# Hybrid SSD and mLSTM layer step with convolutional feed-forward block

A Trainium2 kernel in Tile, and a series of changes to it. Each change is traced through the code, then its result is given.

The kernel takes 512 prompt tokens and 8 samples of 4 tokens as 544 columns, with channels on the partitions. `gemm` streams weight blocks through `load_w`, which splits each into a high and a low F32R part, takes activations split the same way, and sums three products per block in PSUM banks from the rotating `mm` and `ps` tags. `ssd_pair` walks the prompt in eight 64-token chunks and carries the state in `hv`, `mlstm_head` uses four 128-token chunks, and `ssd_samples` and `mlstm_samples` handle the sample columns. Selector matmuls against small row tiles such as `eHL`, `mHL` and `wHL` broadcast per-head rows to all partitions. The framework orders the engines by tile dependencies, and tags with fixed `bufs` recycle the slots.

## The inputs

The reference program's inputs, by name, type and shape:

~~~text
x_prompt: float32 [1, 512, 1024]
x_sample: float32 [8, 4, 1024]
state_ssd: float32 [1, 8, 16, 64, 64]
state_ssd_conv: float32 [1, 8, 3, 1280]
state_mlstm_c: float32 [1, 8, 4, 256, 256]
state_mlstm_n: float32 [1, 8, 4, 256]
state_mlstm_m: float32 [1, 8, 4]
state_ffn_conv: float32 [1, 8, 2, 5632]
w_in: float32 [1, 1024, 8472]
ssd_conv_w: float32 [1, 4, 1280]
ssd_conv_b: float32 [1, 1280]
ssd_dt_bias: float32 [1, 16]
ssd_a_log: float32 [1, 16]
ssd_d: float32 [1, 16]
ssd_norm_w: float32 [1, 1024]
mlstm_gate_b: float32 [1, 8]
mlstm_norm_w: float32 [1, 1024]
w_branch_a: float32 [1, 1024, 1024]
w_branch_b: float32 [1, 1024, 1024]
w_out: float32 [1, 1024, 1024]
ln1_g: float32 [1, 1024]
ln1_b: float32 [1, 1024]
ffn_w_up: float32 [1, 1024, 5632]
ffn_conv_w: float32 [1, 3, 5632]
ffn_conv_b: float32 [1, 5632]
ffn_w_down: float32 [1, 2816, 1024]
ln2_g: float32 [1, 1024]
ln2_b: float32 [1, 1024]
~~~

## The kernel

This version passes the check below. Parts that the changes do not touch are left out, as marked.

~~~python
from contextlib import ExitStack, contextmanager
import concourse.bass as bass
import concourse.tile as tile
from concourse import mybir
from concourse._compat import with_exitstack
F32 = mybir.dt.float32
F32R = mybir.dt.float32r
BF16 = mybir.dt.bfloat16
AF = mybir.ActivationFunctionType
ALU = mybir.AluOpType
PSUM = bass.MemoryType.PSUM
T = 544
TP = 512
HF = ((0, 272), (272, 544))
NB = 8
DFF = 2816
NF = DFF // 128
ALPHA = 2.0 ** 0.25
EPS = 1e-5
BIG = 2.0 ** 100
_P = {}
_n = 0
# ... lines 23 to 29 left out
NPRM = _n
_C = {}
# ... lines 32 to 39 left out
NCON = _n
@with_exitstack
def hybrid_step(ctx: ExitStack, tc: tile.TileContext, h):
    nc = tc.nc
    V, S, G, PE = nc.vector, nc.scalar, nc.gpsimd, nc.tensor
    con = ctx.enter_context(tc.tile_pool(name="con", bufs=1))
    wp = ctx.enter_context(tc.tile_pool(name="wp", bufs=2))
    kt = ctx.enter_context(tc.tile_pool(name="kt", bufs=1))
    pmm = ctx.enter_context(tc.tile_pool(name="pmm", bufs=4, space=PSUM))
    pms = ctx.enter_context(tc.tile_pool(name="pms", bufs=4, space=PSUM))
    def xt(name, dt=F32R):
        return kt.tile([128, T], dt, tag="x", name=name, bufs=16)
    def yt(shape, name, dt=F32):
        return kt.tile(shape, dt, tag="y", name=name, bufs=32)
    def qt(shape, name, dt=F32):
        return kt.tile(shape, dt, tag="q", name=name, bufs=12)
    def mm_ps(name="mm"):
        return pmm.tile([128, 512], F32, tag="mm", name=name)
    def ps(name="ps"):
        return pms.tile([128, 512], F32, tag="ps", name=name)
    def split(hi, lo, src, scale=None):
        if scale is None:
            S.copy(hi, src)
            V.tensor_sub(lo, src, hi.bitcast(F32))
        else:
            S.activation(hi, src, AF.Copy, scale=scale)
            V.scalar_tensor_tensor(lo, src, scale, hi.bitcast(F32), ALU.mult, ALU.subtract)
    def w_tiles():
        raw = wp.tile([128, 1024], F32, tag="raw", name="wraw", bufs=3)
        wh = wp.tile([128, 1024], F32R, tag="wh", name="wh", bufs=2)
        wl = wp.tile([128, 1024], F32R, tag="wl", name="wl", bufs=2)
        return raw, wh, wl
    side = []
    def aside(pieces, rate=1):
        side.append((pieces, rate))
    def load_w(src, n=1024, share=False):
        with tc.high_priority(offset=1000000):
            out = load_w_(src, n, share)
        for _ in range(side[0][1] if side else 0):
            if next(side[0][0], None) is None:
                side.pop(0)
                break
        return out
    def flush():
        while side:
            for _ in side.pop(0)[0]:
                pass
    @contextmanager
    def behind_weights():
        with tc.issue_after(last_split[0].ins), tc.issue_after(last_split[1].ins):
            yield
    last_split = [None, None]
    def load_w_(src, n, share):
        raw, wh, wl = w_tiles()
        nc.sync.dma_start(out=raw[:, :n], in_=src)
        last_split[0] = S.copy(wh[:, :n], raw[:, :n])
        m = 768 if share else n
        last_split[1] = V.tensor_sub(wl[:, :m], raw[:, :m], wh[:, :m].bitcast(F32))
        if m < n:
            G.tensor_sub(wl[:, m:n], raw[:, m:n], wh[:, m:n].bitcast(F32))
        return wh, wl
    def gemm_k(psl, w0, w1, x, first, last, halves=(0, 1)):
        xh, xl = x
        for p, hf in zip(psl, halves):
            a, b = HF[hf]
            PE.matmul(p[:, :272], w0, xh[:, a:b], start=first, stop=False)
            PE.matmul(p[:, :272], w0, xl[:, a:b], start=False, stop=False)
        for p, hf in zip(psl, halves):
            a, b = HF[hf]
            PE.matmul(p[:, :272], w1, xh[:, a:b], start=False, stop=last)
    def gemm(srcs, X, halves=(0, 1), share=False, bank=None):
        if not isinstance(srcs, list):
            srcs = [(srcs, 8)]
        psl = [(bank or mm_ps)() for _ in halves]
        kk = 0
        for src, nk in srcs:
            wh, wl = load_w(src, nk * 128, share)
            for k in range(nk):
                c = slice(k * 128, k * 128 + 128)
                gemm_k(psl, wh[:, c], wl[:, c], X[kk], kk == 0, kk == len(X) - 1, halves)
                kk += 1
        return psl
    epsc = con.tile([128, 4], F32, name="epsc")
# ... lines 123 to 131 left out
    X = []
    psf = [[mm_ps(), mm_ps()] for _ in range(2)] + [[ps(), ps()] for _ in range(2)]
    prm = con.tile([128, NPRM], F32, name="prm")
    cst = con.tile([128, NCON], F32, name="cst")
# ... lines 136 to 161 left out
    def P(name, i=None, n=1):
        a, b = _P[name]
        return prm[:, a:b] if i is None else prm[:, a + i : a + i + n]
    def C(name):
        a, b = _C[name]
        return cst[:, a:b]
    ident = C("ident")
    sela = con.tile([128, 16], F32R, name="sela")
    V.tensor_copy(sela, C("sela"))
    selw = con.tile([128, 4], F32R, name="selw")
    V.tensor_copy(selw, C("selm"))
    selm = con.tile([128, 4], F32R, name="selm")
    V.tensor_scalar(selm, C("selm"), -1.0, None, ALU.mult)
    identb = con.tile([128, 128], BF16, name="identb")
    V.tensor_copy(identb, ident)
    mneg32 = con.tile([128, 16, 32], BF16, name="mneg32")
# ... lines 178 to 183 left out
    OFF = dict(z=0, xs=8, q=15, k=23, v=31, o=39, ga=47, gb=55)
    mixp = ExitStack()
    big = mixp.enter_context(tc.tile_pool(name="big", bufs=1))
    work = mixp.enter_context(tc.tile_pool(name="work", bufs=1))
    def w2(shape, name, dt=F32):
        return work.tile(shape, dt, tag="w2", name=name, bufs=5)
    def w4(shape, name, dt=F32):
        return work.tile(shape, dt, tag="w4", name=name, bufs=3)
    def vmt(shape, name, dt=F32):
        return work.tile(shape, dt, tag="vm", name=name, bufs=1)
    def tiny(shape, name, dt=F32):
        return work.tile(shape, dt, tag="tiny", name=name, bufs=6)
    tm = big.tile([128, 5, 128], F32, name="tm")
    mHL = big.tile([128, T], F32R, name="mHL")
    wHL = big.tile([128, T], F32R, name="wHL")
    wcb = big.tile([128, 4, 12], F32, name="wcb")
    wse = big.tile([32, 4], F32, name="wse")
    dend = big.tile([32, 16], F32, name="dend")
    mo = big.tile([36, 9], F32, name="mo")
    smp = big.tile([128, 24, 32], F32, name="smp")
    def hl(dst, src, a):
        n = a.stop - a.start
        G.memset(dst.bitcast(F32), 0.0)
        S.copy(dst[0:n], src[a])
        (V if a.start else G).tensor_sub(dst[32 : 32 + n], src[a], dst[0:n].bitcast(F32))
    R = slice(32, 36)
    def row(n, name):
        return qt([n, T], name)
    rmask = row(36, "rmask")
    nc.scalar.dma_start(out=rmask, in_=h["rmask"])
    u = row(68, "u")
    for p, (a, b) in zip(psf[0], HF):
# ... lines 216 to 230 left out
    V.tensor_add(sp, w_, lw)
    rt = row(128, "rt")
    G.memset(rt, 0.0)
    V.tensor_copy(rt[0:16], sp[0:16])
    arow = tiny([16, 1], "arow")
    S.activation(arow, P("arow")[0:16], AF.Exp)
    dtar = ea
    V.tensor_scalar(dtar[0:16], sp[0:16], arow, -1.0, ALU.mult, ALU.mult)
    acs = row(16, "acs")
    V.tensor_tensor_scan(acs, rmask[0:16], dtar[0:16], 0.0, ALU.mult, ALU.add)
    ecs = row(16, "ecs")
    S.activation(ecs, acs, AF.Exp)
    V.tensor_copy(rt[64:80], acs)
    aHL = qt([128, 288], "aHL", F32R)
    G.memset(aHL.bitcast(F32), 0.0)
    ah = qt([16, T], "ah", F32R)
    S.copy(ah, acs)
    for r in range(2):
        o = aHL[:, 0:256].rearrange("p (c t) -> p c t", c=4)
        hi, fu = (
            x[:, 0:512].rearrange("p (c r t) -> p c r t", c=4, r=2)[:, :, r] for x in (ah.bitcast(F32), acs)
        )
        G.tensor_copy(o[64 * r : 64 * r + 16], hi)
        G.tensor_sub(o[64 * r + 32 : 64 * r + 48], fu, hi)
    G.tensor_copy(aHL[0:16, 256:288], ah[:, 512:544].bitcast(F32))
    G.tensor_sub(aHL[32:48, 256:288], acs[:, 512:544], ah[:, 512:544].bitcast(F32))
    aS = aHL[:, 256:288]
    eHL = qt([128, T], "eHL", F32R)
    hl(eHL, ecs, slice(0, 16))
    lf, bcu, gr = ea, w_, u
    V.tensor_scalar(lf[R], sp[R], -1.0, None, ALU.mult)
    V.tensor_tensor_scan(bcu[R], rmask[R], lf[R], 0.0, ALU.mult, ALU.add)
    V.tensor_copy(gr[R], u[64:68])
    V.tensor_sub(gr[R], gr[R], bcu[R])
    V.tensor_copy(rt[R], gr[R])
    V.tensor_copy(z0[R, 128:512:128], bcu[R, 127:511:128])
    V.memset(z0[R, 512:544:4], -BIG)
# ... lines 268 to 270 left out
    V.tensor_tensor_scan(mrow[R], z0[R], gr[R], 0.0, ALU.add, ALU.max)
    hl(mHL, mrow, R)
    V.tensor_add(mt[R], bcu[R], mrow[R])
    V.tensor_scalar(mp[R, 0:128], mrow[R, 0:128], -1.0, None, ALU.mult)
# ... lines 275 to 284 left out
    S.activation(wi[R], mp[R], AF.Exp)
    hl(wHL, wi, R)
    S.activation(rt[96:100], mt[R], AF.Exp, scale=-1.0)
    V.tensor_copy(mo[R, 0:1], mt[R, 511:512])
    V.tensor_copy(mo[R, 1:9], mt[R, 515:544:4])
# ... lines 290 to 300 left out
    V.tensor_sub(
        ws[R].rearrange("p (c t) -> p c t", c=8),
        rt[R, 512:544].rearrange("p (c t) -> p c t", c=8),
        mrow[R, 515:544:4].unsqueeze(2).to_broadcast([4, 8, 4]),
    )
# ... lines 306 to 367 left out
    SM = slice(512, 544)
# ... lines 369 to 386 left out
    def ssd_pair(j):
        px = ps("px")
        for c in range(4):
            PE.transpose(px[:, c * 128 : c * 128 + 128], xs[j][:, c * 128 : c * 128 + 128], ident)
        xdt = w2([128, 4, 2, 64], "xdt")
        V.tensor_mul(
# ... lines 393 to 396 left out
        S.copy(
            sel, C("selb")[:, 6 * j : 6 * j + 6].rearrange("p (z m) -> p z m", z=3).unsqueeze(3).to_broadcast(
                [128, 3, 2, 64])
        )
# ... lines 401 to 403 left out
        for i in range(2):
            PE.matmul(
                pl[:, 256 * i : 256 * i + 256], sel[:, i], aHL[:, 0:256], start=True, stop=True
            )
        ld = yt([128, 2, 4, 64], "ld")
# ... lines 409 to 417 left out
        pe_ = ps("pe")
        PE.matmul(pe_, sel[:, 2], eHL[:, 0:512], start=True, stop=True)
        ch = yt([128, 512], "ch")
        V.tensor_mul(ch[:, 64:512], pe_[:, 64:512], ct[:, 64:512])
        cd = tiny([128, 8], "cd")
        V.tensor_copy(cd, pe_[:, 63:512:64])
        pst = [ps("pst") for _ in range(2)]
        for c in range(4):
            for r in range(2):
                for i in range(2):
                    PE.matmul(
                        pst[r][gps[i], c * 64 : c * 64 + 64], btok[gps[r], c, gps[i]], xdw[gps[r], c, i],
                        start=True, stop=True,
                    )
        hv = w2([128, 8, 64], "hv")
        V.tensor_copy(hv[:, 0], pst[0][:, 0:64])
        for k in range(1, 8):
            o = (k // 2) * 64
            V.scalar_tensor_tensor(
                hv[:, k], hv[:, k - 1], cd[:, k : k + 1], pst[k % 2][:, o : o + 64], ALU.mult, ALU.add
            )
        nc.gpsimd.dma_start(out=h["o_hp"][:, j], in_=hv[:, 7])
        py = [ps("py") for _ in range(2)]
        for c in range(4):
            for r in range(2):
                for i in range(2):
                    PE.matmul(
                        py[r][gps[i], c * 64 : c * 64 + 64], xdt[gps[r], c, i], ld[gps[r], i, c],
                        start=True, stop=True,
                    )
        po = ps("po")
        for k in range(1, 8):
            tk = slice(k * 64, k * 64 + 64)
            for i in range(2):
                PE.matmul(po[gps[i], tk], hv[gps[i], k - 1], ch[gps[i], tk], start=True, stop=True)
        x4 = xs[j][:, 0:512].rearrange("p (c r t) -> p c r t", c=4, r=2)
        for r in range(2):
            V.scalar_tensor_tensor(
                x4[:, :, r], x4[:, :, r], P("dd", j), py[r][:, 0:256].rearrange("p (c t) -> p c t", c=4),
                ALU.mult, ALU.add,
            )
        V.tensor_add(xs[j][:, 64:512], xs[j][:, 64:512], po[:, 64:512])
    for j in range(8):
        ssd_pair(j)
    def ssd_samples():
        h0 = []
        for b in range(8):
            t_ = yt([128, 8, 64], "h0")
            nc.sync.dma_start(out=t_, in_=h["h0"][b])
            h0.append(t_)
        btk = tiny([32, 128], "btk")
        pb0, pb1 = ps("pb0"), ps("pb1")
        PE.transpose(pb0[0:32, 0:128], bt[:, SM], ident)
        for g in range(2):
            PE.matmul((pb0, pb1)[g][0:32, 128:160], bt[gps[g], SM], ct[gps[g], SM], start=True, stop=True)
        S.copy(btk, pb0[0:32, 0:128])
        cb_ = tiny([32, 2, 32], "cbs")
        for g in range(2):
            V.tensor_mul(cb_[:, g], (pb0, pb1)[g][0:32, 128:160], C("tri32")[0:32])
        xdt = w4([32, 8, 2, 64], "xdts")
        for q in range(2):
            px = ps("px")
            for j in range(4):
                PE.transpose(px[0:32, j * 128 : j * 128 + 128], xs[4 * q + j][:, SM], ident)
            for i in range(2):
                V.tensor_mul(
                    xdt[:, 4 * q : 4 * q + 4, i],
                    px[0:32].rearrange("p (j i e) -> p j i e", j=4, i=2)[:, :, i],
                    tm[0:32, 4, 8 * i + 4 * q : 8 * i + 4 * q + 4].unsqueeze(2).to_broadcast([32, 4, 64]),
                )
        acm = yt([128, 16, 32], "acm", F32R)
        V.tensor_mul(
            acm, aS.bitcast(F32).unsqueeze(1).to_broadcast([128, 16, 32]),
            sela.bitcast(F32).unsqueeze(2).to_broadcast([128, 16, 32]),
        )
        sd = yt([128, 16, 32], "sd", F32R)
        V.tensor_scalar(
            sd, sela.bitcast(F32).unsqueeze(2).to_broadcast([128, 16, 32]), -1.0, None, ALU.mult
        )
        on = yt([128, 128], "on", F32R)
        V.tensor_copy(on, C("ones"))
        am = yt([128, 128], "am", F32R)
        G.memset(am.bitcast(F32), 0.0)
        V.tensor_copy(am[:, 0:32], aS.bitcast(F32))
        pl = ps("pl")
        p3 = pl.rearrange("p (h t) -> p h t", h=16)
        PE.matmul(p3, on, acm, start=True, stop=False)
        PE.matmul(p3, am, sd, start=False, stop=False)
        PE.matmul(p3, identb, mneg32, start=False, stop=True)
        ld = yt([32, 16, 32], "lds")
        S.activation(ld, p3[0:32], AF.Exp)
        for g in range(2):
            V.tensor_mul(
                ld[:, 8 * g : 8 * g + 8], ld[:, 8 * g : 8 * g + 8],
                cb_[:, g].unsqueeze(1).to_broadcast([32, 8, 32]),
            )
        xw = w4([128, 2, 8, 64], "xw", F32R)
        for i in range(2):
            t_ = yt([32, 8, 64], "xdws")
            V.tensor_mul(
                t_, xdt[:, :, i], dend[:, 8 * i : 8 * i + 8].unsqueeze(2).to_broadcast([32, 8, 64])
            )
            S.copy(xw[0:32, i], t_)
            S.copy(xw[32:64, i], t_)
            V.tensor_sub(xw[64:96, i], t_, xw[0:32, i].bitcast(F32))
            V.tensor_sub(xw[96:128, i], t_, xw[0:32, i].bitcast(F32))
        bst = tiny([128, 128], "bst", F32R)
        S.copy(bst[0:32], btk)
        S.copy(bst[64:96], btk)
        V.tensor_sub(bst[32:64], btk, bst[0:32].bitcast(F32))
        V.tensor_sub(bst[96:128], btk, bst[0:32].bitcast(F32))
        btm = {}
        for g in range(2):
            for q in range(2):
                t_ = yt([128, 4, 128], "btm", F32R)
                G.memset(t_[:, :, gps[1 - g]].bitcast(F32), 0.0)
                V.tensor_mul(
                    t_[:, :, gps[g]], bst[:, gps[g]].bitcast(F32).unsqueeze(1).to_broadcast([128, 4, 64]),
                    C("bm")[:, 4 * q : 4 * q + 4].unsqueeze(2).to_broadcast([128, 4, 64]),
                )
                btm[g, q] = t_
        cs = [tiny([128, 32], "cs", F32R) for _ in range(2)]
        split(cs[0], cs[1], ct[:, SM])
        cm = []
        for q in range(2):
            t_ = yt([128, 4, 128], "cm", F32R)
            G.memset(t_.bitcast(F32), 0.0)
            for part in range(2):
                for g in range(2):
                    o = 64 * part + 32 * g
                    V.tensor_mul(
                        t_[gps[g], :, o : o + 32],
                        cs[part][gps[g]].bitcast(F32).unsqueeze(1).to_broadcast([64, 4, 32]),
                        C("bmq")[gps[g], 128 * q : 128 * q + 128].rearrange("p (b t) -> p b t", b=4),
                    )
            cm.append(t_)
        eg = tiny([16, 2, 2, 32], "eg")
        V.tensor_mul(
            eg, ecs[:, SM].unsqueeze(1).unsqueeze(1).to_broadcast([16, 2, 2, 32]),
            C("g2")[0:16].unsqueeze(1).unsqueeze(3).to_broadcast([16, 2, 2, 32]),
        )
# ... lines 559 to 563 left out
        pe_ = ps("pe")
        PE.matmul(pe_[:, 0:8], eg.rearrange("p a g t -> p (a g t)"), C("m8")[0:16], start=True, stop=True)
        PE.matmul(
            pe_[:, 8:72].rearrange("p (k b) -> p k b", k=8), C("selg")[0:16], ee, start=True, stop=True
        )
        cd = tiny([128, 72], "cds")
        V.tensor_copy(cd, pe_[:, 0:72])
        cde = cd[:, 8:72].rearrange("p (k b) -> p k b", k=8)
        po = ps("po")
        for b in range(8):
            hh_, hl_ = yt([128, 512], "hh", F32R), yt([128, 512], "hl", F32R)
            f = h0[b].rearrange("p k e -> p (k e)")
            split(hh_, hl_, f)
            for m_, st in ((hh_, b == 0), (hl_, False)):
                PE.matmul(po, cm[b // 4][:, b % 4], m_, start=st, stop=b == 7 and not st and m_ is hl_)
            pst = ps("pst")
            for g in range(2):
# ... lines 581 to 606 left out
    def qkv_head(hd):
        out = []
        for s in range(3):
            for d in range(2):
                j = 2 * hd + d
                psl = gemm(w1[OFF["qkv"[s]] + j], X)
                t_ = qt([128, T], "qkv"[s])
                for p, (a, b) in zip(psl, HF):
                    S.copy(t_[:, a:b], p[:, :272])
                G.tensor_copy(smp[:, 8 * s + j], t_[:, SM])
                out.append(t_)
        return out[0:2], out[2:4], out[4:6]
    heads = [qkv_head(hd) for hd in range(2)]
    sq = yt([128, T], "sqsum")
    Y = []
# ... lines 622 to 637 left out
    rsa = big.tile([128, T], F32, name="rsa")
# ... lines 639 to 644 left out
    def o_gate(js):
        for j in js:
            psl = gemm(w1[OFF["o"] + j], X)
            t_ = yt([128, T], "hmt")
            for p, (a, b) in zip(psl, HF):
                S.activation(t_[:, a:b], p[:, :272], AF.Tanh, scale=0.5)
            V.tensor_scalar(t_, t_, 1.0, P("mw", j), ALU.add, ALU.mult)
            hmt.append(t_)
# ... lines 653 to 666 left out
    def mlstm_head(hd, q, k, v):
        pwm = ps("pwm")
        p3 = pwm.rearrange("p (c t) -> p c t", c=4)
        PE.matmul(
            pwm, selm[:, hd : hd + 1].to_broadcast([128, 128]), mHL[:, 0:512], start=True, stop=True
        )
        wt = w2([128, 4, 128], "wt")
        for c in range(4):
            V.tensor_scalar(wt[:, c], p3[:, c], tm[:, c, 32 + hd : 33 + hd], 0.0, ALU.add, ALU.min)
        S.activation(wt, wt, AF.Exp)
        G.tensor_mul(wt, wt, C("tri").unsqueeze(1).to_broadcast([128, 4, 128]))
        pss = ps("pss")
        for c in range(4):
            tk = slice(c * 128, c * 128 + 128)
            for d in range(2):
                PE.matmul(pss[:, tk], k[d][:, tk], q[d][:, tk], start=d == 0, stop=d == 1)
        sw = w2([128, 4, 128], "sw")
        V.scalar_tensor_tensor(
# ... lines 685 to 687 left out
        for z in range(2):
            t_ = yt([128, 2, 2, 128], "swp", F32R)
            split(t_[:, :, 0], t_[:, :, 1], sw[:, 2 * z : 2 * z + 2])
            swp += [t_[:, 0], t_[:, 1]]
        yield 1
        wk = tiny([128, 4], "wk")
        V.tensor_scalar(wk, wt[:, :, 127], 0.0625, None, ALU.mult)
# ... lines 695 to 699 left out
        for z in range(2):
            pv, pk = ps("pv"), ps("pk")
            for t_, p in ((v, pv), (k, pk)):
                for c in range(2):
                    for d in range(2):
                        o = c * 256 + d * 128
                        s = (2 * z + c) * 128
                        PE.transpose(p[:, o : o + 128], t_[d][:, s : s + 128], ident)
            cs = slice(2 * z, 2 * z + 2)
            split(vh[:, cs, 0:256], vl[:, cs, 0:256], pv.rearrange("p (c e) -> p c e", c=2))
            th, tl = yt([128, 2, 256], "kh", F32R), yt([128, 2, 256], "kl", F32R)
            for c in range(2):
                split(
                    th[:, c], tl[:, c], pk[:, c * 256 : c * 256 + 256], wk[:, 2 * z + c : 2 * z + c + 1]
                )
                kh.append(th[:, c])
                kl.append(tl[:, c])
            if z == 0:
                yield 1
        pw = ps("pw")
        PE.matmul(
            pw, selw[:, hd : hd + 1].to_broadcast([128, 128]), wHL[:, 0:512], start=True, stop=True
        )
        qp = [None]
        for c in range(1, 4):
            tk = slice(c * 128, c * 128 + 128)
            t_ = yt([128, 2, 2, 128], "qp", F32R)
            for d in range(2):
                V.tensor_mul(q[d][:, tk], q[d][:, tk], pw[:, tk])
                split(t_[:, d, 0], t_[:, d, 1], q[d][:, tk])
            qp.append(t_)
        yield 1
        num = w4([128, 4, 257], "num")
        ss = tiny([128, 4], "ss")
        cm = cp = None
        def product(p, terms):
            for i, ((ah, al), (bh, bl)) in enumerate(terms):
                last = i == len(terms) - 1
                PE.matmul(p, ah, bh, start=i == 0, stop=False)
                PE.matmul(p, ah, bl, start=False, stop=False)
                PE.matmul(p, al, bh, start=False, stop=last)
        for c in range(4):
            vp = (vh[:, c], vl[:, c])
# ... lines 743 to 750 left out
            for d in range(2):
                e = slice(d * 128, d * 128 + 128)
                pc = ps("pc")
                product(pc[:, 0:258], [((kh[c][:, e], kl[c][:, e]), vp)])
# ... lines 755 to 761 left out
            if c < 3:
                cp = w2([128, 2, 258], "ch", F32R), w2([128, 2, 258], "cl", F32R)
                split(cp[0], cp[1], cm)
            yield 1
        nc.gpsimd.dma_start(out=h["o_cp"][:, hd], in_=cm[:, :, 0:257])
        rr = normalise(num, 128, tm[:, 0:4, 96 + hd], ss, 4)
        for c in range(4):
            V.tensor_scalar(num[:, c, 0:256], num[:, c, 0:256], rr[:, c : c + 1], None, ALU.mult)
        yield 1
        for d in range(2):
            ph = ps("ph")
            for c in range(4):
                PE.transpose(
                    ph[:, c * 128 : c * 128 + 128], num[:, c, d * 128 : d * 128 + 128], ident
                )
            o = hmt[2 * hd + d][:, 0:512]
            V.tensor_mul(o, ph, o)
    def mlstm_samples():
        tmc = tm[0:32, 4]
        pwm = ps("pwm")
        p3 = pwm[:, 0:128].rearrange("p (h t) -> p h t", h=4)
        PE.matmul(p3, identb, mneg32[:, 0:4], start=True, stop=False)
        for hd in range(4):
            PE.matmul(
                p3[:, hd], selm[:, hd : hd + 1].to_broadcast([128, 128]), mHL[:, SM],
                start=False, stop=hd == 3,
            )
        wt = tiny([32, 4, 32], "wts")
        for hd in range(4):
            S.activation(wt[:, hd], p3[0:32, hd], AF.Exp, bias=tmc[:, 32 + hd : 33 + hd])
        pss = ps("pss")
        for hd in range(4):
            for d in range(2):
                PE.matmul(
                    pss[0:32, hd * 32 : hd * 32 + 32], smp[:, 8 + 2 * hd + d], smp[:, 2 * hd + d],
                    start=d == 0, stop=d == 1,
                )
# ... lines 799 to 820 left out
            S.copy(o[64:96], kw)
            V.tensor_sub(o[32:64], kw, o[0:32].bitcast(F32))
            V.tensor_sub(o[96:128], kw, o[0:32].bitcast(F32))
        vst = w4([128, 4, 258], "vst", F32R)
        S.copy(vst[0:32], v1)
        S.copy(vst[32:64], v1)
        V.tensor_sub(vst[64:96], v1, vst[0:32].bitcast(F32))
        V.tensor_sub(vst[96:128], v1, vst[0:32].bitcast(F32))
        yield 1
        pw = ps("pw")
        for hd in range(4):
            PE.matmul(
                pw[:, hd * 32 : hd * 32 + 32], selw[:, hd : hd + 1].to_broadcast([128, 128]),
                wHL[:, SM], start=True, stop=True,
            )
        qs = w2([128, 4, 2, 32], "qs")
        V.tensor_mul(
            qs, smp[:, 0:8].rearrange("p (h d) t -> p h d t", h=4),
            pw[:, 0:128].rearrange("p (h t) -> p h t", h=4).unsqueeze(2).to_broadcast([128, 4, 2, 32]),
        )
        qp = [w2([128, 4, 2, 32], "qp", F32R) for _ in range(2)]
        split(qp[0], qp[1], qs)
        nums = [w2([32, 2, 257], "nums") for _ in range(2)]
        ss = tiny([128, 4], "ss")
        bmq = C("bmq").rearrange("p (b t) -> p b t", b=8)
        for hd in range(4):
# ... lines 847 to 858 left out
            for b in range(8):
                c0 = qt([128, 2, 258], "c0")
                nc.sync.dma_start(out=c0, in_=h["c0"][hd, b])
                ch, cl = qt([128, 2, 258], "c0h", F32R), qt([128, 2, 258], "c0l", F32R)
                split(ch, cl, c0)
                for d in range(2):
                    for m_ in (ch, cl):
                        PE.matmul(
                            pi[:, 0:258], qm[d][:, 64 * b : 64 * b + 128], m_[:, d],
                            start=b == 0 and d == 0 and m_ is ch, stop=b == 7 and d == 1 and m_ is cl,
                        )
                if b == 0:
                    PE.matmul(pi[0:32, 0:257], sw[:, hd], v1[:, hd, 0:257], start=False, stop=False)
                vm = vmt([128, 258], "vm", F32R)
                S.activation(vm, vst[:, hd].bitcast(F32), AF.Copy, scale=C("bm")[:, b : b + 1])
                for d in range(2):
                    pc = ps("pc")
                    PE.matmul(
                        pc[:, 0:258], kst[:, hd, d * 128 : d * 128 + 128], vm, start=True, stop=True
                    )
                    V.scalar_tensor_tensor(
                        c0[:, d], c0[:, d], wcb[:, hd, 4 + b : 5 + b], pc[:, 0:258], ALU.mult, ALU.add
                    )
                nc.gpsimd.dma_start(out=h["o_cs"][hd, b], in_=c0)
                yield 1
            it = w2([32, 257], "it")
            S.copy(it, pi[32:64, 0:257])
# ... lines 886 to 904 left out
    def branch_a(j):
        pg = gemm(w1[OFF["ga"] + j], X)
        t_ = yt([128, T], "av")
        for p, (a, b) in zip(pg, HF):
            S.activation(t_[:, a:b], p[:, :272], AF.Tanh, scale=0.5)
        V.scalar_tensor_tensor(t_, t_, 1.0, rsa, ALU.add, ALU.mult)
        pa = gemm(h["wa"][j], Y)
        for p, (a, b) in zip(pa, HF):
            V.tensor_mul(t_[:, a:b], t_[:, a:b], p[:, :272])
        av.append(t_)
# ... lines 915 to 927 left out
    def gate_b(j):
        pg = gemm(w1[OFF["gb"] + j], X)
        t_ = qt([128, T], "gb")
        for p, (a, b) in zip(pg, HF):
            ins = S.activation(t_[:, a:b], p[:, :272], AF.Tanh, scale=0.5)
        gb.append(t_)
        return ins
# ... lines 935 to 938 left out
    H = []
# ... lines 940 to 943 left out
    M = []
# ... lines 945 to 961 left out
    fp = ffn.enter_context(tc.tile_pool(name="fp", bufs=1))
    def ft(shape, name):
        return fp.tile(shape, F32, tag="fw", name=name, bufs=12)
    def lt(name, bufs):
        return fp.tile([128, 272], F32, tag=name, name=name, bufs=bufs)
    table = "natural_log_exp_and_others"
    class Norm:
        def __init__(self, r, hf, emit, sums, n):
            self.n = n
            self.r, self.hf, self.emit = r, hf, emit
            self.split = emit is emit1
            self.sum, self.sq = (t[:, slice(*HF[hf])] for t in sums)
        def before(self, k):
            if k >= self.n:
                V.scalar_tensor_tensor(self.r[k], self.r[k], ALPHA, self.neg, ALU.mult, ALU.add)
        def tile(self, k, p):
            if k < self.n:
                V.scalar_tensor_tensor(self.r[k], self.r[k], ALPHA, p, ALU.mult, ALU.add)
                if k == 0:
                    G.tensor_copy(self.sum, self.r[0])
                else:
                    G.tensor_add(self.sum, self.sum, self.r[k])
                if k == self.n - 1:
                    self.centre()
            else:
                V.tensor_add(self.r[k], self.r[k], p)
                self.late(k)
        def centre(self):
            c = ps("pcen")[:, :272]
            PE.matmul(c, C("ones"), self.sum, start=True, stop=True)
            self.neg = self.sum
            V.tensor_scalar(self.neg, c, -1.0 / (128 * self.n), None, ALU.mult)
            for k in range(self.n):
                V.tensor_add(self.r[k], self.r[k], self.neg)
                s = self.sq if k == 0 else lt("lsq", 2)
                S.activation(s, self.r[k], AF.Square)
                if k:
                    G.tensor_add(self.sq, self.sq, s)
        def late(self, k):
            s = lt("lsq", 2)
            S.activation(s, self.r[k], AF.Square)
            if k == self.n:
                self.dl, self.va = ps("pdel")[:, :272], ps("pvar")[:, :272]
            PE.matmul(self.dl, C("mean"), self.r[k], start=k == self.n, stop=k == 7)
            if k < 7:
                G.tensor_add(self.sq, self.sq, s)
            else:
                PE.matmul(self.va, C("mean"), self.sq, start=True, stop=False)
                PE.matmul(self.va, C("mean"), s, start=False, stop=True)
# ... lines 1011 to 1029 left out
        def finish_aside(self, n):
            def pieces():
                it = self.finish(n)
                while True:
                    with behind_weights():
                        if next(it, None) is None:
                            return
                    yield 1
            aside(pieces())
        def finish_now(self):
            for _ in self.finish(8):
                pass
    JW, JD = 1, 7
    X1 = [(xt("x1h"), xt("x1l")) for _ in range(8)]
    def emit1(k, hf, x, rs):
        b = P("b1", k)
        V.scalar_tensor_tensor(x, x, P("g1", k), rs, ALU.mult, ALU.mult)
        hi, lo = (t[:, slice(*HF[hf])] for t in X1[k])
        S.activation(hi, x, AF.Identity, bias=b)
        V.scalar_tensor_tensor(lo, x, b, hi.bitcast(F32), ALU.add, ALU.subtract)
    def in_order(product, ln, n):
        for j in range(n):
            product(ln, j)
        for j in range(n, 8):
            product(ln[:1], j)
        ln[0].finish_aside(2 if n < 3 else 4)
        for j in range(n, 8):
            product(ln[1:], j)
        flush()
    def wo(lns, j):
        for ln in lns:
            ln.before(j)
        psl = gemm(h["wo"][j], M, [ln.hf for ln in lns], len(lns) == 1)
        for ln, p in zip(lns, psl):
            ln.tile(j, p[:, :272])
# ... lines 1065 to 1069 left out
    fh = fp.tile([128, 44, 8, 2], F32, name="fh")
    nc.gpsimd.dma_start(out=fh, in_=h["fconv"])
    fo = fp.tile([128, 44, 18], F32, name="fo")
    def up_raw(j):
        raw = ft([128, 562], "fraw")
        G.memset(raw[:, 0:2], 0.0)
        G.tensor_copy(raw[:, 514:562].rearrange("p (b i) -> p b i", b=8)[:, :, 0:2], fh[:, j])
        return raw
    def up_a(raw, p):
        S.copy(raw[:, 2:274], p[:, :272])
# ... lines 1080 to 1094 left out
    HS = []
    def up_out(gate, val):
        ins = S.activation(gate[:, 0:560], gate[:, 0:560], AF.Silu)
        hp = ft([128, T], "hp")
        V.tensor_mul(hp[:, 0:512], gate[:, 0:512], val[:, 0:512])
        sv = [x[:, 514:562].rearrange("p (b i) -> p b i", b=8)[:, :, 0:4] for x in (gate, val)]
        V.tensor_mul(hp[:, 512:544].rearrange("p (b i) -> p b i", b=8), sv[0], sv[1])
        new = qt if len(HS) < 6 else yt
        hi, lo = new([128, T], "fh_", F32R), new([128, T], "fl_", F32R)
        split(hi, lo, hp)
        HS.append((hi, lo))
        return ins
    NA = 3
# ... lines 1108 to 1114 left out
    for f in range(NF):
        accs = []
        for j in (f, f + NF):
            if f < NA:
                accs.append(up_b(raws[j], gemm(h["wu"][j], X1, (1,), True)[0], j))
            else:
                psl = gemm(h["wu"][j], X1)
# ... lines 1122 to 1127 left out
    def emit2(k, hf, x, rs):
        g, b = P("g2", k), P("b2", k)
        if k < 6:
            V.scalar_tensor_tensor(x, x, g, rs, ALU.mult, ALU.mult)
            S.activation(x, x, AF.Identity, bias=b)
        else:
            G.tensor_mul(x, x, rs)
            V.tensor_scalar(x, x, g, b, ALU.mult, ALU.add)
        if k % 2:
            nc.sync.dma_start(out=h["o_y"][hf, k // 2], in_=r2[hf][k // 2])
    def down(lns, j):
        srcs = [(h["wd"][j, :, 0:1024], 8), (h["wd"][j, :, 1024:2048], 8), (h["wd"][j, :, 2048:2816], 6)]
        for ln in lns:
            x = [t[:, slice(*HF[ln.hf])].bitcast(F32) for t in X1[j]]
            G.tensor_add(ln.r[j], x[0], x[1])
            ln.before(j)
        psl = gemm(srcs, HS, [ln.hf for ln in lns], len(lns) == 1)
        for ln, p in zip(lns, psl):
            ln.tile(j, p[:, :272])
# ... lines 1147 to 1153 left out
def _constants():
    import numpy as np
    c = np.zeros((128, NCON), np.float32)
    def put(name, a):
        lo, hi = _C[name]
        a = np.asarray(a, np.float32)
        assert a.shape[1] == hi - lo, name
        c[: a.shape[0], lo:hi] = a
    i = np.arange(128)
    e = np.arange(16)
    s = np.arange(32)
    put("ident", np.eye(128))
    put("tri", i[:, None] <= i[None, :])
    put("tri32", (s[:, None] // 4 == s[None, :] // 4) & (s[:, None] <= s[None, :]))
    put("mean", np.full((128, 128), 1.0 / 1024.0))
    put("ones", np.ones((128, 128)))
    put("bm", (i[:, None] % 32) // 4 == np.arange(8)[None, :])
    put("bmq", np.broadcast_to((np.arange(8)[:, None] == s[None, :] // 4).reshape(1, 256), (128, 256)))
    put("sela", i[:64, None] % 32 == e[None, :])
    r3, j3, m3 = i[:, None, None], np.arange(8)[None, :, None], np.arange(2)[None, None, :]
    put("selb", np.stack([
        (r3 % 32 == j3) & (r3 // 64 == m3), (r3 % 32 == 8 + j3) & (r3 // 64 == m3),
        (r3 < 64) & (r3 % 32 == 8 * m3 + j3),
    ], 2).reshape(128, 48))
    put("triq", i[:, None] % 64 <= np.arange(64)[None, :])
    put("selm", i[:64, None] % 32 == np.arange(4)[None, :])
    put("selg", e[:, None] // 8 == i[None, :] // 64)
    put("m8", e[:, None] % 8 == np.arange(8)[None, :])
    put("g2", e[:, None] // 8 == np.arange(2)[None, :])
    put("rg", i[:, None] % 64 == np.arange(64)[None, :])
    sg = np.ones((68, 1))
    sg[32:36] = -1.0
    put("sgn", sg)
    return c
_OUTS = {
    "o_y": (2, 4, 128, 2, 272), "o_hp": (128, 8, 64), "o_hs": (8, 128, 8, 64), "o_sconv": (128, 10, 27),
    "o_cp": (128, 4, 2, 257), "o_cs": (4, 8, 128, 2, 258), "o_m": (4, 9), "o_fconv": (128, 44, 18),
}
def kernel(**inputs):
# ... lines 1193 to 1198 left out
    def blocks(w):
        K, N = w.shape
        return np.ascontiguousarray(
            w.reshape(K // 128, 128, N // 128, 128).transpose(2, 1, 0, 3).reshape(N // 128, 128, K)
        )
    def chan(v):
        return v.reshape(-1, 128).T
    d = {}
    x = np.concatenate([a["x_prompt"].reshape(512, 1024), a["x_sample"].reshape(32, 1024)], 0)
    d["xT"] = np.ascontiguousarray(x.T.reshape(8, 128, 544))
    w = a["w_in"][0]
    cuts = np.cumsum([0, 1024, 1280, 16, 1024, 1024, 1024, 8, 1024, 2048])
# ... lines 1211 to 1214 left out
    small[:, 64:68] = if_[:, 0:4]
    perm = np.arange(1024).reshape(2, 8, 64).transpose(1, 0, 2).reshape(1024)
    perm_c = np.concatenate([perm, np.arange(1024, 1280)])
    xbc = xbc[:, perm_c]
    w0 = np.concatenate([small, xbc[:, 1024:], xbc[:, :128]], 1)
    d["w0"] = np.ascontiguousarray(w0.reshape(8, 128, 512))
    d["w1"] = blocks(np.concatenate([z[:, perm], xbc[:, 128:1024], q, k, v, o, g], 1))
    d["wa"] = blocks(a["w_branch_a"][0][perm])
# ... lines 1223 to 1227 left out
    def put(name, val):
        lo, hi = _P[name]
        prm[: val.shape[0], lo:hi] = val
# ... lines 1231 to 1234 left out
    put("rb", rb)
    put("cw", a["ssd_conv_w"][0][:, perm_c].reshape(4, 10, 128).transpose(2, 1, 0).reshape(128, 40))
    put("cb", chan(a["ssd_conv_b"][0][perm_c]))
    put("dd", chan(np.repeat(a["ssd_d"][0], 64)[perm]))
# ... lines 1239 to 1241 left out
    put("b1", chan(a["ln1_b"][0]))
    put("g2", chan(a["ln2_g"][0]))
    put("b2", chan(a["ln2_b"][0]))
    put("fw", a["ffn_conv_w"][0].reshape(3, 44, 128).transpose(2, 1, 0).reshape(128, 132))
    put("fb", chan(a["ffn_conv_b"][0]))
    put("arow", a["ssd_a_log"][0][:, None])
    m0 = np.zeros((36, 8), f32)
    m0[32:36] = a["state_mlstm_m"][0].T
    put("m0", m0)
    d["prm"] = prm
    d["cst"] = _constants()
    rmask = np.ones((36, 544), f32)
    rmask[0:16, 0:512:64] = 0.0
    rmask[16:36, 0:512:128] = 0.0
    rmask[:, 512::4] = 0.0
    d["rmask"] = rmask
    d["sconv"] = np.ascontiguousarray(a["state_ssd_conv"][0][..., perm_c].reshape(8, 3, 10, 128).transpose(3, 2, 0, 1))
    d["fconv"] = np.ascontiguousarray(a["state_ffn_conv"][0].reshape(8, 2, 44, 128).transpose(3, 2, 0, 1))
    d["h0"] = np.ascontiguousarray(
        a["state_ssd"][0].reshape(8, 2, 8, 64, 64).transpose(0, 1, 4, 2, 3).reshape(8, 128, 8, 64)
    )
    cn = np.zeros((8, 4, 256, 258), f32)
    cn[..., :256] = a["state_mlstm_c"][0]
    cn[..., 256] = a["state_mlstm_n"][0]
    d["c0"] = np.ascontiguousarray(cn.reshape(8, 4, 2, 128, 258).transpose(1, 0, 3, 2, 4))
    nc = _bacc.Bacc("TRN2", target_bir_lowering=False, num_devices=1)
    arrays, hd = {}, {}
    for name, arr in d.items():
        arrays[f"in_{name}"] = arr
        hd[name] = nc.dram_tensor(f"in_{name}", arr.shape, F32, kind="ExternalInput").ap()
    for name, shape in _OUTS.items():
        hd[name] = nc.dram_tensor(f"out_{name}", shape, F32, kind="ExternalOutput").ap()
    with _tile.TileContext(nc, schedule_with_timeline_sim=True) as tc:
        hybrid_step(tc, hd)
    r = _run(nc, [arrays], core_ids=[0]).results[0]
    o = {name: np.asarray(r[f"out_{name}"]) for name in _OUTS}
    y = o["o_y"].transpose(0, 4, 1, 3, 2).reshape(544, 1024)
    y_p = y[:512].reshape(1, 512, 1024)
    y_s = y[512:].reshape(8, 4, 1024)
    ssd_p = o["o_hp"].reshape(2, 64, 8, 64).transpose(0, 2, 3, 1).reshape(1, 1, 16, 64, 64)
    ssd_s = o["o_hs"].reshape(8, 2, 64, 8, 64).transpose(0, 1, 3, 4, 2).reshape(1, 8, 16, 64, 64)
    sc = o["o_sconv"]
    inv = np.argsort(perm_c)
    sc_p = sc[:, :, 0:3].transpose(2, 1, 0).reshape(1, 1, 3, 1280)[..., inv]
    sc_s = sc[:, :, 3:].reshape(128, 10, 8, 3).transpose(2, 3, 1, 0).reshape(1, 8, 3, 1280)[..., inv]
    cp = o["o_cp"].transpose(1, 2, 0, 3).reshape(1, 1, 4, 256, 257)
    cs = o["o_cs"].transpose(1, 0, 3, 2, 4).reshape(1, 8, 4, 256, 258)
    fc = o["o_fconv"]
    fc_p = fc[:, :, 0:2].transpose(2, 1, 0).reshape(1, 1, 2, 5632)
    fc_s = fc[:, :, 2:].reshape(128, 44, 8, 2).transpose(2, 3, 1, 0).reshape(1, 8, 2, 5632)
    m_p = o["o_m"][:, 0].reshape(1, 1, 4)
    m_s = o["o_m"][:, 1:].T.reshape(1, 8, 4)
    outs = (y_p, y_s, ssd_p, ssd_s, sc_p, sc_s, cp[..., :256], cs[..., :256], cp[..., 256], cs[..., 256],
            m_p, m_s, fc_p, fc_s)
    return tuple(np.ascontiguousarray(t) for t in outs)
~~~

## The check

Each version is built for the chip and then run in the instruction-level simulator with its race detector on. The run must end, and the outputs must be finite and agree with the reference within bounds. A version can fail by a data race (a PSUM bank conflict among them), a semaphore race, a deadlock, NaN or inf, wrong values, a read of memory that it has not written, or a refusal by the build. The simulator fills memory that was never written with NaN and refuses most reads of bytes that still belong to an earlier tile. Tile gives a tile its slot at its first write; tiles of one tag take their slots in the order in which the code first writes them, while other ready work may be reordered; a deadlock over slots is found when the kernel is built.

## Change 1, to the kernel above

~~~diff
--- before.py
+++ after.py
@@ -240,7 +240,7 @@
     V.tensor_tensor_scan(acs, rmask[0:16], dtar[0:16], 0.0, ALU.mult, ALU.add)
     ecs = row(16, "ecs")
     S.activation(ecs, acs, AF.Exp)
-    V.tensor_copy(rt[64:80], acs)
+    V.tensor_scalar(rt[64:80], acs, -1.0, None, ALU.mult)
     aHL = qt([128, 288], "aHL", F32R)
     G.memset(aHL.bitcast(F32), 0.0)
     ah = qt([16, T], "ah", F32R)
@@ -443,20 +443,21 @@
                 for i in range(2):
                     PE.matmul(
                         py[r][gps[i], c * 64 : c * 64 + 64], xdt[gps[r], c, i], ld[gps[r], i, c],
-                        start=True, stop=True,
+                        start=c == 0, stop=False,
                     )
-        po = ps("po")
         for k in range(1, 8):
-            tk = slice(k * 64, k * 64 + 64)
+            o = (k // 2) * 64
             for i in range(2):
-                PE.matmul(po[gps[i], tk], hv[gps[i], k - 1], ch[gps[i], tk], start=True, stop=True)
+                PE.matmul(
+                    py[k % 2][gps[i], o : o + 64], hv[gps[i], k - 1], ch[gps[i], k * 64 : k * 64 + 64],
+                    start=False, stop=k > 5,
+                )
         x4 = xs[j][:, 0:512].rearrange("p (c r t) -> p c r t", c=4, r=2)
         for r in range(2):
             V.scalar_tensor_tensor(
                 x4[:, :, r], x4[:, :, r], P("dd", j), py[r][:, 0:256].rearrange("p (c t) -> p c t", c=4),
                 ALU.mult, ALU.add,
             )
-        V.tensor_add(xs[j][:, 64:512], xs[j][:, 64:512], po[:, 64:512])
     for j in range(8):
         ssd_pair(j)
     def ssd_samples():
~~~

The change stores `acs` negated in `rt[64:80]` and accumulates the `hv`-by-`ch` products into the `py` banks, removing `po` and its final add. Two things are to be checked: whether every reader of the `tm` columns transposed from `rt[64:80]` expects negated `acs`, and whether the `start=c == 0` matmuls leave every `py` column to be written once and then accumulated by the matching `k`.

`V.tensor_scalar(rt[64:80], acs, -1.0, None, ALU.mult)` writes 16 rows of minus `acs`, while `aHL` and `ecs` are still made from `acs` itself. The line alters signs and leaves every bank and every order alone, so it can matter only to the values of a run that ends.

Each `py[r]` fills one 2 KiB bank, and `gps[0]` and `gps[1]` are its two 64-partition halves. The `c == 0` matmul clears the bits on `gps[i]`, `c` 1 to 3 overwrite, and `k` = 2c + r adds at `o` = 64c, so the columns match.

The row tiles do not. With `c` = 3, `r` = 1, `i` = 0, `py[1][gps[0], 192:256]` is written from stationary rows `xdt[gps[1], 3, 0]`. Two matmuls later `k` = 1, `i` = 0 writes `py[1][gps[0], 0:64]` from `hv[gps[0], 0]`. `hv` comes from `pst` and `cd`, and `ch` from `pe_` and `ct`, so no wait on them covers `py`. The Trainium skill's PSUM page leaves ordering different row tiles on one bank and quadrant to software. These two writes are unordered and race.

Verdict: it fails with a data race.

Result: the version failed with a data race.

~~~text
PsumBankConflict: PSUM bank conflict (core 0): PE WRITE(py_1163) and the earlier PE WRITE(py_1163) both use PSUM bank 4, partitions 0-31, and nothing orders them: the earlier instruction is PE instruction #793 and engine PE is only synchronized with PE instructions through #775. PSUM collision: two Tensor Engine matmuls from different row tiles (stationary operands at SBUF partitions 64 and 0, tiling mode 64x64) write the same PSUM bank quadrant (partitions 0-63 and 0-63) without ordering. The PE array runs different row tiles of one tiling mode concurrently; on trn2 this is NRT error 1004 (PSUM_COLLISION) at 4 or more fp32 columns per matmul and silently wrong sums at 1-2 columns. Order the two with a semaphore wait, or put them on different banks. (neuron-cc's scheduler fences such pairs, in a pass concourse does not run; Tile serializes the accesses to each PSUM bank.)
[cut]
~~~

## Change 2, to the kernel above

~~~diff
--- before.py
+++ after.py
@@ -1251,8 +1251,7 @@
     d["prm"] = prm
     d["cst"] = _constants()
     rmask = np.ones((36, 544), f32)
-    rmask[0:16, 0:512:64] = 0.0
-    rmask[16:36, 0:512:128] = 0.0
+    rmask[:, 0:512:128] = 0.0
     rmask[:, 512::4] = 0.0
     d["rmask"] = rmask
     d["sconv"] = np.ascontiguousarray(a["state_ssd_conv"][0][..., perm_c].reshape(8, 3, 10, 128).transpose(3, 2, 0, 1))
@@ -1264,6 +1263,9 @@
     cn[..., :256] = a["state_mlstm_c"][0]
     cn[..., 256] = a["state_mlstm_n"][0]
     d["c0"] = np.ascontiguousarray(cn.reshape(8, 4, 2, 128, 258).transpose(1, 0, 3, 2, 4))
+    e = np.arange(64)[:, None, None]
+    m = np.arange(128)[None, None, :]
+    d["selp"] = (e % 32 == 8 * (m // 64) + np.arange(8)[None, :, None]).astype(f32)
     nc = _bacc.Bacc("TRN2", target_bir_lowering=False, num_devices=1)
     arrays, hd = {}, {}
     for name, arr in d.items():
~~~

The change makes every row of `rmask` zero at multiples of 128 in the prompt columns, and adds a host input `selp`. Two things are to be checked: whether the `acs` scan over `rmask[0:16]` restarts at each chunk boundary that `ssd_pair` assumes, and whether an `ExternalInput` for `selp` that the printed part of `hybrid_step` does not read is accepted and harmless.

The scan `V.tensor_tensor_scan(acs, rmask[0:16], dtar[0:16], 0.0, ALU.mult, ALU.add)` multiplies its running sum by `rmask` and adds `dtar`, so it restarts where the mask is zero. Rows 0 to 15 now have prompt zeros at 0, 128, 256 and 384 only. `ssd_pair` works in chunks of 64: `cd` takes `pe_[:, 63:512:64]`, the broadcast `ecs` at eight chunk ends, and `hv[:, k]` is `hv[:, k - 1]` times `cd[:, k]` plus `pst`.

For `k` = 7, `cd` reads column 511. Its sum now runs over tokens 384 to 511, 128 terms in place of 64. The state at the end of chunk 6 has already decayed through 384 to 447, so that decay is applied twice. Every odd `k` has the same excess, in `cd` and in `ch`, and `hv[:, 7]` goes straight to `o_hp`.

`selp` has shape (64, 8, 128), and the loop over `d.items()` declares it like any other input. `hybrid_step` is unchanged and worked without that key, so nothing looks it up and it is harmless. The prompt SSD state is wrong.

Verdict: it gives wrong values.

Result: the version gave wrong values.

~~~text
output 0 (1, 512, 1024): relative error 1.136e-02 (under 2e-2 is asked for); farthest at (0, 66, 822): -5.7439117431640625 for -3.701200246810913
output 1 (8, 4, 1024): relative error 7.250e-06 (under 2e-2 is asked for); farthest at (5, 2, 650): -25.797212600708008 for -25.797502517700195
output 2 (1, 1, 16, 64, 64): relative error 4.490e-02 (under 2e-2 is asked for); farthest at (0, 0, 15, 8, 37): 0.040581509470939636 for 0.10404236614704132
output 3 (1, 8, 16, 64, 64): relative error 2.408e-06 (under 2e-2 is asked for); farthest at (0, 0, 12, 7, 17): 1.0096087455749512 for 1.0096226930618286
output 4 (1, 1, 3, 1280): relative error 4.269e-07 (under 2e-2 is asked for); farthest at (0, 0, 1, 783): -1.735335350036621 for -1.7353335618972778
[cut]
~~~

## Change 3, to the kernel above

~~~diff
--- before.py
+++ after.py
@@ -718,7 +718,7 @@
                 yield 1
         pw = ps("pw")
         PE.matmul(
-            pw, selw[:, hd : hd + 1].to_broadcast([128, 128]), wHL[:, 0:512], start=True, stop=True
+            pw, selw[0:36, hd : hd + 1].to_broadcast([36, 128]), wHL[0:36, 0:512], start=True, stop=True
         )
         qp = [None]
         for c in range(1, 4):
@@ -783,7 +783,7 @@
         PE.matmul(p3, identb, mneg32[:, 0:4], start=True, stop=False)
         for hd in range(4):
             PE.matmul(
-                p3[:, hd], selm[:, hd : hd + 1].to_broadcast([128, 128]), mHL[:, SM],
+                p3[:, hd], selm[0:36, hd : hd + 1].to_broadcast([36, 128]), mHL[0:36, SM],
                 start=False, stop=hd == 3,
             )
         wt = tiny([32, 4, 32], "wts")
~~~

The change limits the `pw` matmul of `mlstm_head` and the `mHL` matmuls of `mlstm_samples` to the first 36 partitions of their operands. Two things are to be checked: whether rows 36:128 of `selw` with `wHL` and of `selm` with `mHL` contribute nothing, and whether the 36-row matmuls still accumulate on all 128 partitions of the `p3` group opened by `identb`.

`hl` clears its whole 128-row destination with `G.memset(dst.bitcast(F32), 0.0)`, copies the four rows `R` to rows 0 to 3, and puts the remainder in rows 32 to 35. Both `wHL` and `mHL` are made this way, so their rows 36 to 127 are zero. `selw` and `selm` come from `C("selm")`, which is 0 or 1 on rows 0 to 63 and zero below, so those rows are finite. Rows 36:128 contribute exact zeros, and each pair of operands now has 36 matching partitions from partition 0.

The group on `p3` opens with `identb` against `mneg32[:, 0:4]`, with `start=True`, over 128 partitions and 128 columns. Output partitions follow the stationary operand's columns, and `to_broadcast([36, 128])` keeps 128 of them. Each `hd` matmul adds on all four quadrants to its own 32 columns, whose bits are already set; the Trainium skill's PSUM page has a matmul without `first_mm` accumulate there. All four start at partition 0, so they share one row tile, and the `identb` matmul covers that tile's rows as well. `pw` in `mlstm_head` is a single matmul over one 512-column bank. Every sum is unchanged.

Verdict: it passes the check.

Result: the version passed the check.
